# A change to a kernel

A Trainium2 kernel in Tile. Each change is traced through the code before it is run; then its result is given, and at the end why.

## The inputs

From the reference program:

~~~python
D_MODEL = 1024
BATCH = 1
SEQ = 1024
DEPTH = 1
CHUNK = 64
D_MIX = 2 * D_MODEL
SSD_WIDTH = D_MIX // 2
SSD_HEAD_DIM = 64
SSD_HEADS = SSD_WIDTH // SSD_HEAD_DIM
SSD_GROUPS = 2
SSD_STATE = 128
SSD_CONV = 4
SSD_XBC = SSD_WIDTH + 2 * SSD_GROUPS * SSD_STATE
ML_WIDTH = D_MIX - SSD_WIDTH
ML_HEADS = 8
ML_HEAD_DIM = ML_WIDTH // ML_HEADS
ML_CONV = 4
IN_COLS = (SSD_WIDTH + SSD_XBC + SSD_HEADS) + (4 * ML_WIDTH + 2 * ML_HEADS)
MOE_GROUPS = 4
EXPERTS_PER_GROUP = 8
N_EXPERTS = MOE_GROUPS * EXPERTS_PER_GROUP
TOP_K = 2
D_EXPERT = D_MODEL // 2
EPS = 1e-6
STAB_INIT = -1e30
HY_WIDTH = 512
HY_GROUPS = 8
HY_ORDER = 2
HY_EMB = 33
HY_BANDS = (HY_EMB - 1) // 2
HY_FILT_HIDDEN = 64
HY_FAST_DECAY = 0.3
HY_SLOW_DECAY = 1.5
HY_DECAY_TARGET = 1e-2
HY_MAX_DECAY = math.log(HY_DECAY_TARGET) / HY_FAST_DECAY
HY_MIN_DECAY = math.log(HY_DECAY_TARGET) / HY_SLOW_DECAY
HY_COLS = 3 * HY_WIDTH
RW_WIDTH = 512
RW_HEAD = 64
RW_HEADS = RW_WIDTH // RW_HEAD
RW_LORA_W = 64
def setup_inputs(seed=0):
    out = dict(first_inputs(seed))
    for name, value in second_inputs(seed + 1).items():
        if name != "x":
            out[name + "_2"] = value
    return out
def setup_inputs(seed=0):
    import zlib
    import numpy as np
    out = dict(_drawn_inputs(seed))
    spreads = {}
    factors = {'ssd_norm_w': 2.738,
     'ml_conv_b': 3.201,
     'ml_i_bias': 64.0,
     'ml_norm_w': 3.235,
     'router_g_b': 13.501,
     'router_e_b': 4.642,
     'rw_w2_2': 5.351,
     'rw_a0_2': 8.0,
     'rw_k_k_2': 25.177,
     'rw_k_a_2': 4.755,
     'rw_gn_w_2': 8.0,
     'rw_gn_b_2': 30.002,
     'ln1_b_2': 2.794,
     'ln2_b_2': 2.881,
     'norm2_w': 2.953,
     'hy_conv_b_2': 3.834,
     'hy_sin_freq_2': 3.174}
    for name, (base, spread) in spreads.items():
        noise = np.random.default_rng([zlib.crc32(name.encode()), seed]).standard_normal(out[name].shape)
        drawn = base * np.exp(spread * noise) if base else spread * noise
        out[name] = __import__('jax').numpy.asarray(drawn.astype(out[name].dtype))
    for name, factor in factors.items():
        out[name] = (out[name] * factor).astype(out[name].dtype)
    return out
~~~

## The kernel

This version passes the check below. Parts that the changes do not touch are left out, as marked.

~~~python
import math
from contextlib import ExitStack
import concourse.bass as bass
import concourse.tile as tile
from concourse import mybir
import concourse._compat as _compat
def _quiet(msg, *args, **kwargs):
    pass
_compat.warn_once_per_call_stack = _quiet
_compat.log.warn_once_per_call_stack = _quiet
try:
    bass.log.warn_once_per_call_stack = _quiet
# ... lines 13 to 23 left out
P = 128
D = 1024
# ... lines 26 to 36 left out
class Kern:
    def __init__(self, tc, I, out, dbg=None, stop=None):
        self.const_in = {n: a for n, a in I.items() if n.startswith("c_")}
        self.tc, self.nc, self.I, self.out = tc, tc.nc, I, out
        self.dbg = dbg or {}
        self.stop = stop
    def body(self):
        nc, tc = self.nc, self.tc
        with ExitStack() as ctx:
# ... lines 46 to 48 left out
            self.rp = ctx.enter_context(tc.tile_pool(reuse_waits="tile", name="route", bufs=1))
            self.consts()
            with tc.tile_pool(reuse_waits="tile", name="consts1", bufs=1) as cp1:
# ... lines 52 to 56 left out
                if self.stop == "moe":
                    for _ in self.fill:
                        pass
                    self.fill_pools.close()
# ... lines 61 to 90 left out
    def split(self, h, l, raw, scale=None, eng=None):
        nc = self.nc
        if scale is None:
            nc.scalar.copy(h, raw)
# ... lines 95 to 106 left out
    def strassen(self, pg, fr, wr, p, load, operand, first, tok=False, nC=3, pool=()):
# ... lines 108 to 110 left out
        if tok:
            half = lambda x: x
# ... lines 113 to 115 left out
        else:
            half = lambda x: x.rearrange("p k (m c) -> p k m c", m=2)
# ... lines 118 to 123 left out
        for op in (1, 2, 3, 6, 7, 4, 5) if first else (1, 2, 6, 7, 4, 5, 3):
            w = wr.tile([P, 2, 4, 256], F32R, name="sw")
            h, l = w[:, 0], w[:, 1]
            if op in (6, 3) and S2 is None:
                S2 = half(p.tile([P, 4, 256], F32, name="sS2", bufs=1))
# ... lines 129 to 132 left out
            self.split(half(h), half(l), {1: A11, 2: A12, 3: A12, 4: A22, 5: A21, 6: S2, 7: A11}[op],
                       eng=nc.gpsimd if op in pool else None)
            xh, xl = operand(op)
            for m, s in enumerate(st):
# ... lines 137 to 145 left out
                if op == 1:
                    U = s["U"] = p.tile([P, 512], F32, name="sU", bufs=2)
                    nc.scalar.copy(U, ps)
# ... lines 149 to 153 left out
                if first and op == 3:
                    nc.scalar.copy(C12, ps)
# ... lines 156 to 163 left out
    def rsqrt(self, pool, x, shape, name):
        nc = self.nc
        yi = pool.tile(shape, I32, name=name + "_y")
        t = pool.tile(shape, F32, name=name + "_t")
# ... lines 168 to 186 left out
    def rstd(self, pool, ss, n, eps, name, shape=(P, 1)):
        nc = self.nc
        r = pool.tile(list(shape), F32, name=name)
        nc.vector.tensor_scalar(r, ss, 1.0 / n, eps, op0=ALU.mult, op1=ALU.add)
        return self.rsqrt(pool, r, list(shape), name)
# ... lines 192 to 194 left out
    def block1(self):
        nc, tc, I, dp = self.nc, self.tc, self.I, self.dp
        w_in = I["w_in"][0]
        dt_ = lambda n, shape=(L, 1024): dp.tile(list(shape), F32, name=n)
# ... lines 199 to 204 left out
        self.ahead, self.ring, self.ahead_w = ExitStack(), [], []
        self.pieces = [(m, x, q) for e in range(33) for m, x in ((0, e), (1, e), (2, e - 1)) if 0 <= x < 32 for q in range(4)]
        cG = ExitStack()
# ... lines 208 to 211 left out
        with ExitStack() as cA:
            pst = cA.enter_context(tc.tile_pool(reuse_waits="tile", name="pst1", bufs=1, space=PSUM))
            pg = cA.enter_context(tc.tile_pool(reuse_waits="tile", name="pg", bufs=2, space=PSUM))
            with ExitStack() as cB:
                psm = cB.enter_context(tc.tile_pool(reuse_waits="tile", name="psm", bufs=1, space=PSUM))
                gm = self.ahead.enter_context(tc.tile_pool(reuse_waits="tile", name="gates2", bufs=1, side="right"))
# ... lines 218 to 225 left out
                cS = ExitStack()
                sp = cS.enter_context(tc.tile_pool(reuse_waits="tile", name="ssd", bufs=2, side="right"))
# ... lines 228 to 232 left out
                cS.close()
                nw = self.rp.tile([P, 16], F32, name="nw")
# ... lines 235 to 249 left out
                def out(y, x):
                    yh, yl = y
                    for half in range(2):
                        sl = slice(half * 512, half * 512 + 512)
# ... lines 254 to 266 left out
            pre = self.ahead.enter_context(tc.tile_pool(reuse_waits="tile", name="pre", bufs=1, side="right"))
            w2 = cG.enter_context(tc.tile_pool(reuse_waits="tile", name="wo2", bufs=1, side="right"))
# ... lines 269 to 277 left out
            self.LG = self.rp.tile([P, NT, 36], F32, name="LG")
# ... lines 279 to 281 left out
            for c in range(NT):
# ... lines 283 to 301 left out
                for q in range(2):
# ... lines 303 to 305 left out
                    nc.scalar.copy(h2T[:, q * 4:q * 4 + 4], pt)
# ... lines 307 to 310 left out
            cG.close()
# ... lines 312 to 330 left out
    def in_1(self, w_in, xs_d, z_d, v_d, o_d, bc_d, q_d, k_d, g_d):
        nc, tc, I = self.nc, self.tc, self.I
        with ExitStack() as cB:
# ... lines 334 to 340 left out
            with tc.tile_pool(reuse_waits="tile", name="xload", bufs=1, side="right") as xp:
# ... lines 342 to 352 left out
                for g in ((0, 1), (2, 3), (4, 5, 6, 7)):
# ... lines 354 to 358 left out
                    for n, c in enumerate(g):
                        j, cj, xt = c // 4, slice(c % 4 * P, c % 4 * P + P), xts[c]
                        nc.vector.scalar_tensor_tensor(xt, xt, r[:, n:n + 1], n1, op0=ALU.mult, op1=ALU.mult)
                        for i in range(2):
# ... lines 363 to 366 left out
                            nc.scalar.copy(b, pt)
# ... lines 368 to 397 left out
            def tokmajor(c0, dst, gate=0, first=False):
                for _, Cs in products(c0, True, first):
                    pass
                for m, C in enumerate(Cs):
                    for j in range(2):
                        pending.append(lambda C=C[:, j], t0=j * 512 + m * 256, j=j: stored(C, j, dst[t0:t0 + 256], gate))
            def stored(C, j, dst, gate):
                if gate == 2:
                    nc.scalar.activation(C, C, AF.Tanh, scale=0.5)
                elif gate == 1:
# ... lines 408 to 413 left out
            with tc.tile_pool(reuse_waits="tile", name="conv", bufs=1, side="right") as tp:
                cw = tp.tile([P, 28, 4], F32, name="cw")
                cb = tp.tile([P, 28], F32, name="cb")
# ... lines 417 to 431 left out
                def convolved(ct, x):
# ... lines 433 to 438 left out
                    else:
                        xst = us[:, ct % 2].rearrange("p (c n) -> p c n", c=NT)
                        for q in range(2):
# ... lines 442 to 445 left out
                            nc.scalar.copy(xst[:, q * 4:q * 4 + 4], pt)
# ... lines 447 to 455 left out
                def gates():
# ... lines 457 to 464 left out
                    for j, ops in enumerate((((1, 0), (2, 1)), ((5, 0), (1, 0), (3, 1)))):
# ... lines 466 to 468 left out
                        nc.scalar.copy(graw[:, j * 512:j * 512 + 512], ps[:32])
# ... lines 470 to 484 left out
    def carve(self, t):
        at = [0]
        def piece(shape):
            n = math.prod(shape)
            x = t[:, at[0]:at[0] + n]
            at[0] += n
            return x.rearrange("p (a b) -> p a b", b=shape[1]) if len(shape) == 2 else x
        return piece
    def ssd_gates(self, t, t2, psm, pt):
        nc, I = self.nc, self.I
# ... lines 495 to 501 left out
        for x, i in ((X[:, :, :16], 0), (self.igate, 16), (X[:, :, 16:], 24)):
            n = x.shape[2]
# ... lines 504 to 521 left out
        self.S = [None, None]
    def softplus(self, t, X, shape):
        nc = self.nc
        e = t(shape)
        nc.vector.scalar_tensor_tensor(e, X, -1.0, X, op0=ALU.mult, op1=ALU.max)
        nc.scalar.activation(e, e, AF.Exp, scale=-1.0)
        s = t(shape)
# ... lines 529 to 531 left out
        s2 = t(shape)
        nc.vector.tensor_tensor(s2, s, s, op=ALU.mult)
        p = t(shape)
# ... lines 535 to 541 left out
    def ssd_chunk(self, sp, psm, c, bc_d, xs_d, z_d, y_d):
# ... lines 543 to 546 left out
        for g in range(2):
# ... lines 548 to 581 left out
            if c < NT - 1:
# ... lines 583 to 587 left out
                nc.scalar.copy(bk, bp)
# ... lines 589 to 591 left out
                if c == 0:
                    nc.scalar.copy(Sn, stp)
# ... lines 594 to 604 left out
    def mlstm_gates(self, gp, mgt, psm):
        nc = self.nc
        def t1(shape, name):
            return (gp if name in ("Mrow", "mg", "dln", "cscale") else mgt).tile(shape, F32, name=name)
        iT = t1([8, L], "iT")
        lT = t1([8, L], "lT")
        for src, dst in ((self.igate, iT), (self.lf, lT)):
            for q in range(2):
# ... lines 613 to 615 left out
                nc.scalar.copy(dst[:, q * 512:q * 512 + 512], pt)
# ... lines 617 to 631 left out
        gd = t1([8, 4, NT], "gd")
# ... lines 633 to 660 left out
    def mlstm_chunk(self, mp, psm, c, q_d, k_d, v_d, yn_d):
# ... lines 662 to 676 left out
        for h0, n in ((0, 3), (3, 3), (6, 2)):
# ... lines 678 to 692 left out
            if c == 0:
                nc.scalar.copy(nd[:, hs], npx)
# ... lines 695 to 700 left out
            if Cn is not None:
# ... lines 702 to 710 left out
                if c == 0:
                    nc.scalar.copy(Cn[:, hs], cp_)
# ... lines 713 to 746 left out
    def route(self, rq, rp, psm):
        nc = self.nc
        def t1(shape, name, dt=F32):
            keep = name in ("idx", "eid", "pos", "tokk", "ovtab", "novi", "gcol")
            return (rq if keep else rp).tile(shape, dt, name=name)
        LG = self.LG
        ohg, gi, mg = self.first_max(rp, LG[:, :, :4], 4, "rg")
# ... lines 754 to 763 left out
        oh1, k1, m1 = self.first_max(rp, es, 8, "re")
        es2 = t1([P, NT, 8], "es2")
        nc.vector.scalar_tensor_tensor(es2, oh1, -BIG, es, op0=ALU.mult, op1=ALU.add)
        oh2, k2, m2 = self.first_max(rp, es2, 8, "rf")
        g = t1([P, 2, NT], "gate")
# ... lines 769 to 773 left out
        eid = t1([P, 2, NT], "eid")
        nc.vector.scalar_tensor_tensor(eid[:, 0], gi, 8.0, k1, op0=ALU.mult, op1=ALU.add)
        nc.vector.scalar_tensor_tensor(eid[:, 1], gi, 8.0, k2, op0=ALU.mult, op1=ALU.add)
        OH = t1([P, 2, NT, 32], "OH")
        for k in range(2):
            nc.vector.tensor_tensor(OH[:, k], self.iota[:, None, :32].to_broadcast([P, NT, 32]),
                                    eid[:, k, :, None].to_broadcast([P, NT, 32]), op=ALU.is_equal)
        cnt = t1([P, NT, 32], "cnt")
        nc.vector.tensor_tensor(cnt, OH[:, 0], OH[:, 1], op=ALU.add)
        pp = psm.tile([P, NT, 32], F32, name="pp", tag="s")
        nc.tensor.matmul(pp, self.up_strict, cnt, start=True, stop=True)
        pt = psm.tile([P, NT, 32], F32, name="ptt", tag="s")
        nc.tensor.matmul(pt, self.ones, cnt, start=True, stop=True)
        base = t1([P, NT + 1, 32], "base")
        nc.vector.memset(base[:, 0], 0.0)
        for j in range(NT):
            nc.vector.tensor_tensor(base[:, j + 1], base[:, j], pt[:, j], op=ALU.add)
        ne = base[:, NT]
        nc.vector.tensor_tensor(base[:, :NT], base[:, :NT], pp, op=ALU.add)
        pos = t1([P, 2, NT], "pos")
        tmp = t1([P, NT, 32], "rtmp")
        tok = t1([P, NT], "tokid")
        nc.gpsimd.iota(tok, pattern=[[P, NT]], base=0, channel_multiplier=1, allow_small_or_imprecise_dtypes=True)
        tokk = t1([P, 2, NT, 2], "tokk")
        for k in range(2):
            nc.vector.tensor_tensor(tmp, OH[:, k], base[:, :NT], op=ALU.mult)
            nc.vector.tensor_reduce(pos[:, k], tmp, axis=AX.X, op=ALU.add)
            nc.vector.tensor_copy(tokk[:, k, :, 0], tok)
            nc.vector.tensor_scalar(tokk[:, k, :, 1], g[:, k], 0.5, None, op0=ALU.mult)
        R = t1([P, 2, NT, 2, 32], "RK")
        for k in range(2):
            nc.vector.tensor_tensor(R[:, k], OH[:, k, :, None, :].to_broadcast([P, NT, 2, 32]),
                                    tokk[:, k, :, :, None].to_broadcast([P, NT, 2, 32]), op=ALU.mult)
        lp = psm.tile([P, 2, 32], F32, name="lst", tag="s")
        i = 0
        for t in range(NT):
            for k in range(2):
                po = rp.tile([P, P], F32, name="po", bufs=3)
                nc.vector.tensor_scalar(po, self.iota, pos[:, k, t:t + 1], None, op0=ALU.is_equal)
                nc.tensor.matmul(lp, po, R[:, k, t], start=i == 0, stop=i == 15)
                i += 1
        inv = t1([P, 32], "inv")
        nc.vector.tensor_scalar(inv, ne, self.pcol, float(1 << 20), op0=ALU.is_le, op1=ALU.mult)
        idx = t1([P, 32], "idx", I32)
        nc.vector.tensor_tensor(idx, lp[:, 0], inv, op=ALU.add)
        gcol = t1([P, 32], "gcol")
        nc.vector.tensor_copy(gcol, lp[:, 1])
        self.idx, self.gcol = idx, gcol
        NOV = 15
        ov = t1([P, 32], "ov")
        th = t1([P, 32, 7], "th")
        thr = t1([P, 7], "thr")
        nc.vector.tensor_scalar(thr, self.iota[:, 1:8], 128.0, None, op0=ALU.mult)
        nc.vector.tensor_tensor(th, ne[:, :, None].to_broadcast([P, 32, 7]),
                                thr[:, None, :].to_broadcast([P, 32, 7]), op=ALU.is_gt)
        nc.vector.tensor_reduce(ov, th, axis=AX.X, op=ALU.add)
        cum = t1([P, 32], "ovcum")
        nc.vector.tensor_tensor_scan(cum, self.ones[:, :32], ov, 0.0, op0=ALU.mult, op1=ALU.add)
        ovb = t1([P, 32], "ovb")
        nc.vector.tensor_tensor(ovb, cum, ov, op=ALU.subtract)
        A = t1([P, NOV, 32], "ovA")
        B = t1([P, NOV, 32], "ovB")
        jb = self.iota[:, :NOV, None].to_broadcast([P, NOV, 32])
        nc.vector.tensor_tensor(A, cum[:, None, :].to_broadcast([P, NOV, 32]), jb, op=ALU.is_gt)
        nc.vector.tensor_tensor(B, ovb[:, None, :].to_broadcast([P, NOV, 32]), jb, op=ALU.is_le)
        nc.vector.tensor_tensor(A, A, B, op=ALU.mult)
        tab = t1([P, 3, NOV], "ovtab")
        nc.vector.tensor_tensor(B, A, self.iota[:, None, :32].to_broadcast([P, NOV, 32]), op=ALU.mult)
        nc.vector.tensor_reduce(tab[:, 0], B, axis=AX.X, op=ALU.add)
        nc.vector.tensor_tensor(B, jb, ovb[:, None, :].to_broadcast([P, NOV, 32]), op=ALU.subtract)
        nc.vector.tensor_scalar(B, B, 1.0, 128.0, op0=ALU.add, op1=ALU.mult)
        nc.vector.tensor_tensor(B, B, A, op=ALU.mult)
        nc.vector.tensor_reduce(tab[:, 1], B, axis=AX.X, op=ALU.add)
        nc.vector.tensor_tensor(B, A, ne[:, None, :].to_broadcast([P, NOV, 32]), op=ALU.mult)
        nc.vector.tensor_reduce(tab[:, 2], B, axis=AX.X, op=ALU.add)
        nov = t1([P, NOV + 1], "novi", I32)
        nc.vector.tensor_copy(nov[:, :NOV], tab[:, 0])
        nc.vector.tensor_copy(nov[:, NOV:], cum[:, 31:])
        self.tab, self.nov, self.pos, self.eid, self.tokk, self.NOV = tab, nov, pos, eid, tokk, NOV
    def expert(self, ep, psm, pst, pg, gi, gate, wg, wu, wd, next_raw):
        nc = self.nc
        X = ep.tile([P, D], F32, name="X")
        nc.gpsimd.memset(X, 0.0)
        nc.gpsimd.indirect_dma_start(out=X, out_offset=None, in_=self.h2_d,
                                     in_offset=bass.IndirectOffsetOnAxis(ap=gi, axis=0),
                                     bounds_check=L - 1, oob_is_err=False)
        XTh = ep.tile([P, 8, P], F32R, name="XTh")
        XTl = ep.tile([P, 8, P], F32R, name="XTl")
        for q in range(2):
            pt = pst.tile([P, 4, P], F32, name="pt")
            for t in range(4):
                nc.tensor.transpose(pt[:, t], X[:, (q * 4 + t) * P:(q * 4 + t + 1) * P], self.ident)
            self.split(XTh[:, q * 4:q * 4 + 4], XTl[:, q * 4:q * 4 + 4], pt)
        def wload(w, q, down=False):
            shape = [P, D] if down else [P, 2, 512]
            eng = nc.gpsimd if q == 1 else nc.vector
            raw = next_raw(self.piece(w, q, down))
            h = ep.tile(shape, F32R, name="ewh", tag="ewh", bufs=4)
            l = ep.tile(shape, F32R, name="ewl", tag="ewl", bufs=4)
            self.split(h, l, raw, eng=eng)
            return h, l
        yield
        pgu = []
        for w in (wg, wu):
            ps = psm.tile([P, 512], F32, name="pgu", tag="s")
            for q in range(4):
                h, l = wload(w, q)
                for k in range(2):
                    for i, (a, b) in enumerate(((XTh, h), (XTh, l), (XTl, h))):
                        nc.tensor.matmul(ps, a[:, q * 2 + k], b[:, k], start=q == 0 and k == 0 and i == 0,
                                         stop=q == 3 and k == 1 and i == 2)
            pgu.append(ps)
            yield
        th = ep.tile([P, 512], F32, name="eth", bufs=1)
        nc.scalar.activation(th, pgu[0], AF.Tanh, scale=0.5)
        nc.vector.scalar_tensor_tensor(th, th, 1.0, pgu[0], op0=ALU.add, op1=ALU.mult)
        nc.vector.tensor_tensor(th, th, pgu[1], op=ALU.mult)
        Hh = ep.tile([P, 4, P], F32R, name="Hh", bufs=1)
        Hl = ep.tile([P, 4, P], F32R, name="Hl", bufs=1)
        pt = pst.tile([P, 4, P], F32, name="pt")
        for t in range(4):
            nc.tensor.transpose(pt[:, t], th[:, t * P:(t + 1) * P], self.ident)
        self.split(Hh, Hl, pt)
        yield
        py = pg.tile([P, D], F32, name="g", tag="g")
        for q in range(4):
            h, l = wload(wd, q, True)
            for half in range(2):
                sl = slice(half * 512, half * 512 + 512)
                for i, (a, b) in enumerate(((Hh, h), (Hh, l), (Hl, h))):
                    nc.tensor.matmul(py[:, sl], a[:, q], b[:, sl], start=q == 0 and i == 0, stop=q == 3 and i == 2)
        Y = ep.tile([P, D], F32, name="Y", bufs=1)
        nc.scalar.activation(Y, py, AF.Copy, scale=gate)
        nc.gpsimd.indirect_dma_start(out=self.x1_d, out_offset=bass.IndirectOffsetOnAxis(ap=gi, axis=0),
                                     in_=Y, in_offset=None, bounds_check=L - 1, oob_is_err=False,
                                     compute_op=ALU.add)
        yield
    def moe(self):
        nc, tc, I = self.nc, self.tc, self.I
        why = "counted on chip, within these bounds for any input"
        W = [I[n][0] for n in ("exp_w_gate", "exp_w_up", "exp_w_down")]
        with ExitStack() as cD:
            psm = cD.enter_context(tc.tile_pool(reuse_waits="tile", name="psm2", bufs=3, space=PSUM))
            pst = cD.enter_context(tc.tile_pool(reuse_waits="tile", name="pst2", bufs=1, space=PSUM))
            pg = cD.enter_context(tc.tile_pool(reuse_waits="tile", name="pg2", bufs=1, space=PSUM))
            rq = cD.enter_context(tc.tile_pool(reuse_waits="tile", name="routing", bufs=1))
            ep = cD.enter_context(tc.tile_pool(reuse_waits="tile", name="exp", bufs=2))
            pre = self.ahead.enter_context(tc.tile_pool(reuse_waits="tile", name="pre2", bufs=1, side="right"))
            self.load_ahead(pre, 11)
            with tc.tile_pool(reuse_waits="tile", name="routet", bufs=1, side="right") as rt:
                self.route(rq, rt, psm)
            own = [(ep, f"eraw{i}") for i in range(7)]
            ring = self.ring + own
            turn = len(self.ahead_w)
            def next_raw(_):
                nonlocal turn
                if not self.ahead_w:
                    self.load_piece(*ring[turn % len(ring)])
                    turn += 1
                return self.ahead_w.pop(0)
            def next_over(src):
                nonlocal turn
                turn += 1
                t = ep.tile(list(src.shape), F32, name="eraw", tag=own[turn % 7][1], bufs=1)
                nc.sync.dma_start(t, src)
                return t
            def start(e):
                x = self.expert(ep, psm, pst, pg, self.idx[:, e:e + 1], self.gcol[:, e:e + 1],
                                *(w[e] for w in W), next_raw)
                next(x)
                return x
            for e in range(32):
                if e == 8:
                    ring, turn = own, 0
                    self.ahead.close()
                    cF = self.fill_pools = ExitStack()
                    psf = cF.enter_context(tc.tile_pool(reuse_waits="tile", name="psf", bufs=2, space=PSUM, side="right"))
                    fp = cF.enter_context(tc.tile_pool(reuse_waits="tile", name="filt", bufs=1, side="right"))
                    fw = cF.enter_context(tc.tile_pool(reuse_waits="tile", name="filtw", bufs=2, side="right"))
                    fill = self.fill = self.hyena_filters(psf, fp, fw)
                if e >= 8:
                    next(fill, None)
                if e == 0:
                    now = start(0)
                ahead = start(e + 1) if e < 31 else None
                next(now)
                if e:
                    next(last)
                next(now)
                if e:
                    next(last)
                last, now = now, ahead
            next(last)
            next(last)
            n = nc.values_load(self.nov[0:1, self.NOV:], min_val=0, max_val=self.NOV,
                               skip_runtime_bounds_check_because=why)
            with tc.If(n > 0):
                with tc.For_i(0, n, 1) as i:
                    e = nc.values_load(self.nov[0:1, bass.ds(i, 1)], min_val=0, max_val=31,
                                       skip_runtime_bounds_check_because=why)
                    tb = ep.tile([P, 3], F32, name="otb")
                    for j in range(3):
                        nc.vector.tensor_copy(tb[:, j:j + 1], self.tab[:, j, bass.ds(i, 1)])
                    pm = ep.tile([P, 2, NT], F32, name="opm")
                    nc.vector.tensor_scalar(pm, self.pos, tb[:, 1:2], None, op0=ALU.subtract)
                    sel = ep.tile([P, 2, NT], F32, name="osel")
                    nc.vector.tensor_scalar(sel, self.eid, tb[:, 0:1], None, op0=ALU.is_equal)
                    R = ep.tile([P, 2, NT, 2], F32, name="oR")
                    nc.vector.tensor_tensor(R, self.tokk, sel[:, :, :, None].to_broadcast([P, 2, NT, 2]), op=ALU.mult)
                    lp = psm.tile([P, 2], F32, name="olst", tag="s")
                    for t in range(NT):
                        for k in range(2):
                            po = ep.tile([P, P], F32, name="opo")
                            nc.vector.tensor_scalar(po, self.iota, pm[:, k, t:t + 1], None, op0=ALU.is_equal)
                            nc.tensor.matmul(lp, po, R[:, k, t], start=t == 0 and k == 0, stop=t == 7 and k == 1)
                    inv = ep.tile([P, 1], F32, name="oinv")
                    nc.vector.tensor_tensor(inv, tb[:, 2:3], tb[:, 1:2], op=ALU.subtract)
                    nc.vector.tensor_scalar(inv, inv, self.pcol, float(1 << 20), op0=ALU.is_le, op1=ALU.mult)
                    ix = ep.tile([P, 1], I32, name="oix")
                    nc.vector.tensor_tensor(ix, lp[:, 0:1], inv, op=ALU.add)
                    gc = ep.tile([P, 1], F32, name="ogc")
                    nc.vector.tensor_copy(gc, lp[:, 1:2])
                    for _ in self.expert(ep, psm, pst, pg, ix, gc,
                                         *(w[bass.ds(e, 1)].rearrange("o k c -> (o k) c") for w in W), next_over):
                        pass
        self.dump("h2", self.h2_d)
    def combine(self, xh, xl):
        nc, tc, I = self.nc, self.tc, self.I
        with ExitStack() as c0:
# ... lines 1003 to 1026 left out
    def transpose_split(self, psm, x, xh, xl, c, tag="s"):
# ... lines 1028 to 1034 left out
    def hyena_filters(self, psm, p, w):
        nc, tc, I = self.nc, self.tc, self.I
# ... lines 1037 to 1057 left out
        for i in range(3):
            a = w.tile([64, L], F32, name="fa", tag="HR", bufs=1)
            n = w.tile([64, L], F32, name="fn", tag="HS", bufs=1)
            for half in range(2):
                sl = slice(half * 512, half * 512 + 512)
# ... lines 1063 to 1078 left out
        for o in range(2):
            for half in range(2):
                ch = slice(half * 256, half * 256 + 256)
# ... lines 1082 to 1118 left out
                for kb in range(2):
                    HS = w.tile([P, 4, 256], F32, name="HS", bufs=1)
                    ef, gd = self.dft(psm, w, Fh, Fl, sp, kb, "S")
# ... lines 1122 to 1124 left out
                    self.bf(HS[:, 2], h_[:, 0], gd[:, 0], ALU.subtract)
                    self.bf(HS[:, 3], h_[:, 0], gd[:, 0], ALU.add)
# ... lines 1127 to 1140 left out
    def dft(self, psm, w, Fh, Fl, z, kb, kind, rs=(0, 1)):
# ... lines 1142 to 1154 left out
        nc.scalar.copy(t, pss[1])
# ... lines 1156 to 1160 left out
    def block2(self, load_x2):
        nc, tc, I, dp = self.nc, self.tc, self.I, self.dp
        dt_ = lambda shape, name: dp.tile(shape, F32, name=name)
# ... lines 1164 to 1167 left out
        S = {n: dt_(sh, n) for n, sh in (
# ... lines 1169 to 1172 left out
        rp = self.b2p = self.stack.enter_context(tc.tile_pool(reuse_waits="tile", name="b2", bufs=1))
        self.WS = rp.tile([64, 2, 8, 16], F32, name="WS")
        with ExitStack() as cA:
# ... lines 1176 to 1180 left out
            self.fill_pools.close()
            wp = cA.enter_context(tc.tile_pool(reuse_waits="tile", name="w2", bufs=2))
            tp = cA.enter_context(tc.tile_pool(reuse_waits="tile", name="cv2", bufs=2))
# ... lines 1184 to 1186 left out
            cT = ExitStack()
            pst = cT.enter_context(tc.tile_pool(reuse_waits="tile", name="pst", bufs=1, space=PSUM))
            cp_ = ExitStack()
            psm = cp_.enter_context(tc.tile_pool(reuse_waits="tile", name="psm4", bufs=2, space=PSUM))
            ri = cp_.enter_context(tc.tile_pool(reuse_waits="tile", name="rwi", bufs=1))
            rk = cp_.enter_context(tc.tile_pool(reuse_waits="tile", name="rwk", bufs=1))
# ... lines 1193 to 1204 left out
                wh = wp.tile([P, 8, P], F32R, name="wh2")
# ... lines 1206 to 1211 left out
            def mix3(i):
                dst = tp.tile([P, L], F32, name="cv")
                ed = tp.tile([P, 1], F32, name="edge")
                add = nc.vector.scalar_tensor_tensor
                before, this, after = (ct[:, i, n:n + 1] for n in range(3))
                for sl, ps in proj(i * P if i < 12 else 1536 + (i - 12) * P):
# ... lines 1218 to 1220 left out
                    if a == 0:
                        nc.scalar.copy(ed, ps[:, 511:])
# ... lines 1223 to 1227 left out
            self.rwkv_prep(rk, ri, tp, psm, pst, mix3, S)
            cp_.close()
            cTab = ExitStack()
            tab2 = cTab.enter_context(tc.tile_pool(reuse_waits="tile", name="tab2", bufs=1, side="right"))
            cTab1 = ExitStack()
            tab1 = cTab1.enter_context(tc.tile_pool(reuse_waits="tile", name="tab1", bufs=1, side="right"))
            for i in range(12):
# ... lines 1235 to 1238 left out
                for mb in range(2):
# ... lines 1240 to 1243 left out
                    ev = tp.tile([P, 4, P], F32, name="cev", bufs=1)
                    nc.scalar.copy(ev, pt)
                    nc.scalar.dma_start((v_t if i < 4 else x1_t)[mb][:, :, (i % 4) * P:(i % 4 + 1) * P], ev)
            cT.close()
            c1 = ExitStack()
            psr = c1.enter_context(tc.tile_pool(reuse_waits="tile", name="psr", bufs=1, space=PSUM, side="right"))
            rc = c1.enter_context(tc.tile_pool(reuse_waits="tile", name="rwc", bufs=2, side="right"))
# ... lines 1251 to 1261 left out
            for i in range(16):
                t = tp.tile([P, L], F32, name="tgt", tag="cv")
# ... lines 1264 to 1267 left out
        with ExitStack() as c2:
            c2.callback(cTab.close)
            c2.callback(cTab1.close)
            cH = c2.enter_context(ExitStack())
# ... lines 1272 to 1274 left out
            cN = c2.enter_context(ExitStack())
# ... lines 1276 to 1288 left out
            c1.close()
            cTab1.close()
            m_d = self.rwkv_out(z_d, tg_d)
            cN.close()
            cH.close()
            cTab.close()
            self.block2_out(S["yr"], m_d, tg_d)
    def rwkv_prep(self, rk, ri, tp, psm, pst, mix3, S):
        nc, I = self.nc, self.I
# ... lines 1298 to 1300 left out
        w2 = rk.tile([P, 512], F32, name="rw2")
        a2 = rk.tile([P, 512], F32, name="ra2")
        for d in range(2):
            nc.sync.dma_start(w0[:, d], I["rw_w0_2"][0, d].rearrange("(t p) -> p t", p=P))
            nc.sync.dma_start(a0[:, d], I["rw_a0_2"][0, d].rearrange("(t p) -> p t", p=P))
        nc.sync.dma_start(w2, I["rw_w2_2"][0].rearrange("d r c -> (d r) c"))
        nc.sync.dma_start(a2, I["rw_a2_2"][0].rearrange("d r c -> (d r) c"))
        nc.vector.tensor_scalar(w0, w0, 0.5, None, op0=ALU.mult)
        nc.vector.tensor_scalar(a0, a0, 0.5, None, op0=ALU.mult)
        g2 = rk.tile([P, 512], F32, name="rg2", tag="kkn")
        nc.sync.dma_start(g2, I["rw_g2_2"][0])
        kkw = col("kkw", I["rw_k_k_2"][0])
        ka = col("ka", I["rw_k_a_2"][0])
        rkw = col("rkw", I["rw_r_k_2"][0].rearrange("h p -> (h p)"))
        kah = rk.tile([P, 4], F32, name="kah")
        nc.vector.tensor_scalar(kah, ka, 0.5, None, op0=ALU.mult)
        kac = rk.tile([P, 4], F32, name="kac")
        nc.vector.tensor_scalar(kac, ka, -0.5, 1.0, op0=ALU.mult, op1=ALU.add)
        rst = rk.tile([P, 513], F32, name="rst2")
        nc.vector.memset(rst, 1.0)
        nc.vector.memset(rst[:, ::64], 0.0)
        jm = rk.tile([P, 64], F32, name="jm", tag="n2x")
        nc.vector.tensor_copy(jm[0:64], self.jp[0:64, 0:64])
        nc.vector.tensor_copy(jm[64:128], self.jp[64:128, 64:128])
        gm = rk.tile([P, 2, 2, 64], F32, name="gmask")
        up, dn = slice(0, 64), slice(64, 128)
        rev = jm[:, ::-1]
        for d, (at, ra, sk, rk_) in enumerate((((jm[up], ALU.is_gt), (jm[up], ALU.is_ge), (jm[dn], ALU.is_gt), (jm[dn], ALU.is_ge)),
                                               ((jm[up], ALU.is_gt), (rev[up], ALU.is_ge), (rev[dn], ALU.is_lt), (jm[dn], ALU.is_le)))):
            nc.vector.tensor_scalar(gm[up, d, 0], at[0], 0.0, -1.0, op0=at[1], op1=ALU.mult)
            nc.vector.tensor_scalar(gm[up, d, 1], ra[0], 0.0, None, op0=ra[1])
            nc.vector.tensor_scalar(gm[dn, d, 0], sk[0], 0.0, None, op0=sk[1])
            nc.vector.tensor_scalar(gm[dn, d, 1], rk_[0], 0.0, None, op0=rk_[1])
        blk = rk.tile([P, P], F32, name="blk")
        nc.vector.memset(blk, 0.0)
        nc.vector.memset(blk[0:64, 0:64], 1.0)
        nc.vector.memset(blk[64:128, 64:128], 1.0)
        sel = rk.tile([P, 2], F32, name="sel")
        nc.vector.tensor_copy(sel[:, 0:1], blk[:, 0:1])
        nc.vector.tensor_copy(sel[:, 1:2], blk[:, 64:65])
        tw = rk.tile([P, L], F32, name="tw")
        wa = rk.tile([P, L], F32, name="wa")
        nc.scalar.activation(tw, mix3(12 + 12), AF.Tanh)
        nc.gpsimd.tensor_copy(wa, mix3(12 + 13))
        gd = rk.tile([P, 8, 4, 64], F32, name="gd", tag="AB", bufs=2).rearrange("p c a t -> p (c a t)")[:, :L]
        nc.scalar.activation(gd, mix3(12 + 14), AF.Tanh, scale=0.5)
        nc.vector.tensor_scalar(gd, gd, 0.5, 0.5, op0=ALU.mult, op1=ALU.add)
        for j in range(4):
            for half in range(2):
                sl = slice(half * 512, half * 512 + 512)
                ps = psm.tile([P, 512], F32, name="gps", tag="s")
                nc.tensor.matmul(ps, g2[:, j * P:(j + 1) * P], gd[:, sl], start=True, stop=True)
                ev = tp.tile([P, 512], F32, name="cev", bufs=1)
                nc.scalar.copy(ev, ps)
                nc.sync.dma_start(S["g"][j * P:(j + 1) * P, sl], ev)
        DC = math.exp(-0.5) / 2.0
        C3 = lambda a: a.rearrange("p (c t) -> p c t", t=64)
        selT = self._selT(rk, psm, sel)
        def normalised(k, j):
            kk = rk.tile([P, L], F32, name="kkn")
            nc.vector.tensor_scalar(kk, k, kkw[:, j:j + 1], None, op0=ALU.mult)
            pn = pst.tile([P, 8, 2], F32, name="pn", tag="pt")
            for half in range(2):
                sq = tp.tile([P, 512], F32, name="sq", tag="cev", bufs=1)
                nc.scalar.activation(sq, kk[:, half * 512:half * 512 + 512], AF.Square)
                for t in range(4):
                    nc.tensor.matmul(pn[:, half * 4 + t], sq[:, t * P:(t + 1) * P], sel, start=True, stop=True)
            n2 = rk.tile([P, 8, 2], F32, name="n2")
            nc.vector.tensor_scalar(n2, pn, 1e-24, None, op0=ALU.max)
            rs = self.rsqrt(rk, n2, [P, 8, 2], "rsk")
            for half in range(2):
                sl = slice(half * 512, half * 512 + 512)
                pr = pst.tile([2, 4, P], F32, name="pr", tag="pt")
                for t in range(4):
                    nc.tensor.transpose(pr[:, t], rs[:, half * 4 + t], self.ident)
                rr_ = tp.tile([2, 512], F32, name="rsr", tag="cev", bufs=1)
                nc.scalar.copy(rr_, pr.rearrange("p a b -> p (a b)"))
                pb = pst.tile([P, 512], F32, name="pb", tag="pt")
                nc.tensor.matmul(pb, selT, rr_, start=True, stop=True)
                nc.vector.tensor_tensor(kk[:, sl], kk[:, sl], pb, op=ALU.mult)
            nc.sync.dma_start(S["rkv"][3, j * P:(j + 1) * P], kk)
        def inputs(j):
            js = slice(j * P, (j + 1) * P)
            for i in (1, 0, 2):
                cv = mix3(12 + 4 * i + j)
                nc.scalar.dma_start(S["rkv"][i, js], cv)
                if i == 1:
                    normalised(cv, j)
            for q in range(2):
                pt = pst.tile([P, 4, P], F32, name="pt", tag="pt")
                for t in range(4):
                    nc.tensor.transpose(pt[:, t], cv[:, (q * 4 + t) * P:(q * 4 + t + 1) * P], self.ident)
                ev = tp.tile([P, 4, P], F32, name="cev", bufs=1)
                nc.scalar.copy(ev, pt)
                nc.scalar.dma_start(S["vt"][q * 512:q * 512 + 512, js].rearrange("(t p) n -> p t n", p=P), ev)
        def unit(j, hf, d):
            js = slice(j * P, (j + 1) * P)
            sl = slice(hf * 512, hf * 512 + 512)
# ... lines 1399 to 1408 left out
            E = rk.tile([P, 512], F32, name="E", bufs=2)
# ... lines 1410 to 1442 left out
            nc.vector.tensor_tensor(AB[:, :, 3], C3(A), C3(cw), op=ALU.mult)
            if d == 0:
                nc.gpsimd.tensor_copy(kds, A)
            else:
                nc.gpsimd.tensor_tensor(kds, kds, A, op=ALU.add)
            for h in range(2):
                nc.sync.dma_start(S["X"][d, cs, :64, j * 2 + h].rearrange("c p n -> p c n"),
                                  AB[h * 64:h * 64 + 64, :, 0:2].rearrange("p c a t -> p c (a t)"))
            if hf == 1:
                for h in range(2):
                    nc.sync.dma_start(self.WS[:, d, j * 2 + h], wsl[d][h * 64:h * 64 + 64])
            yield
            for q in range(2):
                SC = rk.tile([P, 4, 6, 64], F32, name="SC", bufs=2)
                qs = slice(hf * 8 + q * 4, hf * 8 + q * 4 + 4)
                for h in range(2):
                    hs = slice(h * 64, h * 64 + 64)
                    ps = psm.tile([P, 4, 2, 64], F32, name="nps", tag="s")
                    for c in range(4):
                        nc.tensor.matmul(ps[:, c], AB[hs, q * 4 + c, 2:].rearrange("p a t -> p (a t)"),
                                         AB[hs, q * 4 + c, :2], start=True, stop=True)
                    nc.vector.tensor_tensor(SC[:, :, 1:6:4] if h else SC[:, :, 0:4:3], ps,
                                            gm[:, d][:, None].to_broadcast([P, 4, 2, 64]), op=ALU.mult)
                pt = psm.tile([P, 4, P], F32, name="pt", tag="s")
                for c in range(4):
                    nc.tensor.transpose(pt[:, c], AB[:, q * 4 + c, 2:].rearrange("p a t -> p (a t)"), self.ident)
                nc.scalar.copy(SC[:, :, 2:5:2], pt.rearrange("p c (h n) -> p c h n", h=2))
                nc.sync.dma_start(S["SC"][d, qs, :, j].rearrange("c p n -> p c n"),
                                  SC[:, :, 2:].rearrange("p c a n -> p c (a n)"))
                nc.sync.dma_start(S["NA"][d, :, qs, j * 2:j * 2 + 2].rearrange("i c h t -> i c (h t)"),
                                  SC[0:64, :, :2].rearrange("i c h t -> i c (h t)"))
                for h in range(2):
                    nc.sync.dma_start(S["X"][d, qs, 64:, j * 2 + h, :64].rearrange("c i t -> i c t"),
                                      SC[64:128, :, h])
            if d == 1:
                nc.vector.scalar_tensor_tensor(kds, kds, rkw[:, j:j + 1], r, op0=ALU.mult, op1=ALU.mult)
                ps = psm.tile([P, 512], F32, name="bps", tag="s")
                nc.tensor.matmul(ps, blk, kds, start=True, stop=True)
                v = rk.tile([P, 512], F32, name="rv")
                nc.sync.dma_start(v, S["rkv"][2, js, sl])
                nc.vector.tensor_tensor(v, v, ps, op=ALU.mult)
                nc.sync.dma_start(S["bv"][js, sl], v)
            yield
        before, invs = None, [self.rwkv_inv(ri, psm, j, S) for j in range(4)]
        for n in range(16):
            j, hf, d = n // 4, n // 2 % 2, n % 2
            if n % 4 == 0:
                inputs(j)
            u = unit(j, hf, d)
            next(u)
            if before:
                next(before)
            before = u
            for lag in (4, 8, 99):
                if n >= lag and (n - lag) % 4 == 0:
                    next(invs[(n - lag) // 4], None)
        next(before)
        for inv in invs:
            for _ in inv:
                pass
    def _cols(self, pool, name, ap, n):
        t = pool.tile([P, n], F32, name=name)
        self.nc.sync.dma_start(t, ap.rearrange("(t p) -> p t", p=P))
        return t
    def _selT(self, pool, psm, sel):
        if getattr(self, "_selT_", None) is None:
            nc = self.nc
            ps = psm.tile([2, P], F32, name="selps", tag="s")
            nc.tensor.transpose(ps, sel, self.ident)
            t = pool.tile([2, P], F32, name="selT")
            nc.scalar.copy(t, ps)
            self._selT_ = t
        return self._selT_
    def rwkv_inv(self, rk, psm, j, S):
        nc = self.nc
        NA_d, H_d, HT_d = S["NA"], S["H"], S["HT"]
        U = rk.tile([P, 32, 32], F32, name="Ublk")
        Hh = rk.tile([P, 32, 32], F32, name="Hblk")
        p0 = lambda d, b, h: ((d * 2 + b) * 2 + h) * 16
        for d in range(2):
            for h in range(2):
                for b in range(2):
                    src = NA_d[d, b * 32:b * 32 + 32, :, j * 2 + h, b * 32:b * 32 + 32]
                    q = p0(d, b, h)
                    nc.sync.dma_start(U[q:q + 16], src.rearrange("i c t -> c i t"))
        nc.gpsimd.memset(Hh, 0.0)
        nc.gpsimd.memset(Hh.rearrange("p a b -> p (a b)")[:, ::33], 1.0)
        tmp = rk.tile([P, 16 * 16], F32, name="tmpH")
        for s in range(31):
            n, m = 31 - s, s + 1
            tv = tmp[:, :m * n].rearrange("p (m n) -> p m n", m=m)
# ... lines 1534 to 1542 left out
        TT = rk.tile([P, 2, 16, 64], F32, name="TT")
# ... lines 1544 to 1553 left out
        for h in range(2):
# ... lines 1555 to 1559 left out
            for d in range(2):
                nc.scalar.copy(W[ro[d]], ps[ro[d]])
# ... lines 1562 to 1564 left out
            for d in range(2):
                nc.scalar.copy(TT[ri[d], h, :, 32:], ps[ri[d]])
# ... lines 1567 to 1569 left out
    def rwkv_step(self, rc, psr, step, S):
# ... lines 1571 to 1592 left out
        for (SA, SC, UV, SV), x in zip(T, X):
# ... lines 1594 to 1596 left out
            nc.scalar.copy(UV[lo], up)
# ... lines 1598 to 1610 left out
    def chain_out(self, rc, psr, S):
        nc = self.nc
        lo = slice(0, 64)
        for d, c, SA, SC, UV, SV, X in self.chain_y:
# ... lines 1615 to 1619 left out
            nc.scalar.copy(Y, yp.rearrange("p h n -> p (h n)"))
            nc.scalar.dma_start(S["ytok"][d, c * 64:c * 64 + 64], Y)
        self.chain_y = []
    def hyena_mixer(self, FG, psm, hyp, hyw, v_t, x1_t, x2_T, z_d):
        zs = []
        for half in range(2):
            zt = hyp.tile([P, 8, 256], F32, name="zt")
            for b in range(2):
                self.nc.scalar.dma_start(zt[:, b * 4:b * 4 + 4], v_t[b][:, :, half * 256:half * 256 + 256])
            zs.append(zt)
        a, b = ([self.hyena(o, half, zs, psm, hyp, hyw, FG, x1_t, x2_T, z_d) for half in range(2)] for o in range(2))
# ... lines 1631 to 1634 left out
    def hyena(self, o, half, zs, psm, hyp, hyw, FG, x1_t, x2_T, z_d):
# ... lines 1636 to 1639 left out
        ch = slice(half * 256, half * 256 + 256)
        def dft(kb, cs):
# ... lines 1642 to 1651 left out
            for i in range(2):
                nc.scalar.copy(t[i], pss[i])
# ... lines 1654 to 1658 left out
        zt = zs[half]
        UV = hyp.tile([P, 2, 8, 256], F32, name="UV")
        for kb in range(2):
# ... lines 1662 to 1667 left out
            ef, gd = dft(kb, 1)
# ... lines 1669 to 1672 left out
            V(ZR[:, 2], ch_[:, 0], gd[:, 1], op=ALU.add)
            Q(ZR[:, 3], ch_[:, 0], gd[:, 1], op=ALU.subtract)
            V(ZS[:, 0], ef[:, 0], ef[:, 1], op=ALU.add)
            Q(ZS[:, 1], ef[:, 1], ef[:, 0], op=ALU.subtract)
            V(ZS[:, 2], ch_[:, 1], gd[:, 0], op=ALU.subtract)
            Q(ZS[:, 3], ch_[:, 1], gd[:, 0], op=ALU.add)
# ... lines 1679 to 1703 left out
        if o == 0:
            zt = zs[half] = hyp.tile([P, 8, 256], F32, name="zt")
# ... lines 1706 to 1718 left out
        else:
            for t in range(2):
                cht = half * 2 + t
# ... lines 1722 to 1755 left out
        nc, I = self.nc, self.I
# ... lines 1757 to 1808 left out
    def rwkv_out(self, yr_d, tg_d):
        nc, tc = self.nc, self.tc
        m_d = self.dp.tile([D, L], F32, name="m_d")
        with ExitStack() as c0:
            psm = c0.enter_context(tc.tile_pool(reuse_waits="tile", name="psm5", bufs=2, space=PSUM, side="right"))
            p = c0.enter_context(tc.tile_pool(reuse_waits="tile", name="out1", bufs=2, side="right"))
# ... lines 1815 to 1824 left out
    def block2_out(self, z_d, m_d, tg_d):
        nc, tc, I = self.nc, self.tc, self.I
        x3_d = self.dp.tile([L, D], F32, name="x3_d")
        with ExitStack() as c0:
            cM = c0.enter_context(ExitStack())
            mxp = cM.enter_context(tc.tile_pool(reuse_waits="tile", name="mixT", bufs=1))
            mh, ml = zip(*([mxp.tile([P, 8, 512], F32R, name=f"m{n}{i}") for n in "hl"] for i in range(2)))
            cW = c0.enter_context(ExitStack())
            wop = cW.enter_context(tc.tile_pool(reuse_waits="tile", name="wo3", bufs=1, side="right"))
            with ExitStack() as c3:
# ... lines 1835 to 1859 left out
            cF = c0.enter_context(ExitStack())
# ... lines 1861 to 1865 left out
            with ExitStack() as c3:
# ... lines 1867 to 1871 left out
                for c in range(NT):
# ... lines 1873 to 1884 left out
                    for i in range(2):
# ... lines 1886 to 1888 left out
                        nc.scalar.copy(B[i][j][:, :, cj], pt)
# ... lines 1890 to 1902 left out
            cW.close()
            h_d = self.ffn_hidden(cF, pg, mxp, xr, fr, X, {7: T3, 5: B12, 6: B11, 4: B21, 3: B22})
            cF.close()
            cM.close()
            self.ffn_down(pg, h_d, x3_d)
    def ffn_hidden(self, cF, pg, mxp, xr, fr, X, raw_x):
        nc, tc, I = self.nc, self.tc, self.I
# ... lines 1910 to 1912 left out
        x7 = cF.enter_context(tc.tile_pool(reuse_waits="tile", name="x7", bufs=1, side="right"))
# ... lines 1914 to 1923 left out
        for f in range(FF // 256):
            fs = slice(f * 256, f * 256 + 256)
            def load(pool):
                raw = pool.tile([P, 8, 512], F32, name="sraw")
                for i, n in enumerate(("gate", "up")):
# ... lines 1929 to 1940 left out
    def ffn_down(self, pg, h_d, x3_d):
        nc, tc, I = self.nc, self.tc, self.I
        wd, out = I["ffn_w_down_2"][0], self.out[0]
        V, Q = nc.vector.tensor_tensor, nc.gpsimd.tensor_tensor
        S = 3
        with ExitStack() as c0:
            p = c0.enter_context(tc.tile_pool(reuse_waits="tile", name="dout", bufs=4))
            r1 = c0.enter_context(tc.tile_pool(reuse_waits="tile", name="draw1", bufs=1))
            zp = c0.enter_context(tc.tile_pool(reuse_waits="tile", name="dz", bufs=10))
            ap = c0.enter_context(tc.tile_pool(reuse_waits="tile", name="dacc", bufs=1))
            r2 = c0.enter_context(tc.tile_pool(reuse_waits="tile", name="draw2", bufs=1))
            rp = lambda nm: r1 if nm in ("A00", "B00", "A10", "B10") else r2
            acc = {i: ap.tile([P, 4, 512], F32, name=f"acc{i}") for i in range(1, 8)}
            z = lambda dt=F32R: zp.tile([P, S, 512], dt, name="z")
            for n in range(3):
                A, B = {}, {}
                for t, src, nm in ((A, h_d, "A"), (B, wd, "B")):
                    for k, c in ((0, 0), (1, 0), (0, 1), (1, 1)):
                        x = rp(f"{nm}{k}{c}").tile([P, S, 512], F32, name=f"{nm}{k}{c}")
# ... lines 1960 to 1964 left out
                for op in (1, 2, 7, 5, 6, 4, 3):
# ... lines 1966 to 1982 left out
                    for t in range(4):
# ... lines 1984 to 1993 left out
                        elif n == 0:
                            nc.scalar.copy(a, ps)
# ... lines 1996 to 2001 left out
            for f in range(nk):
                for t, src, i in ((A, h_d, 0), (B, wd, 1)):
                    tag = f"{'AB'[i]}{f // 2}{f % 2}"
                    x = rp(tag).tile([P, 2, 512], F32, name="x", tag=tag)
                    nc.sync.dma_start(x, src[(k0 + f) * P:(k0 + f + 1) * P].rearrange("p (j c) -> p j c", j=2))
                    h = zp.tile([P, S, 512], F32R, name="z")
                    l = rp(last).tile([P, 2, 512], F32R, name="xl", tag=last)
                    last = tag
                    nc.scalar.copy(h[:, :2], x)
# ... lines 2011 to 2059 left out
def kernel(**inputs):
# ... lines 2061 to 2065 left out
    for name, a in {**inputs, **shape_constants()}.items():
        a = np.ascontiguousarray(a)
        arrays["in_" + name] = a
        aps[name] = nc.dram_tensor("in_" + name, a.shape, mybir.dt.from_np(a.dtype), kind="ExternalInput").ap()
# ... lines 2070 to 2074 left out
~~~

## The check

Each version is built for the chip and then run in the instruction-level simulator with its race detector on. The run must end, and the outputs must be finite and agree with the reference within bounds. A version can fail by a data race, a semaphore race, a deadlock, NaN or inf, wrong values, a read of memory that it has not written, or a refusal by the build. The simulator fills memory that was never written with NaN and refuses most reads of bytes that still belong to an earlier tile. Tile gives a tile its slot at its first write; tiles of one tag take their slots in the order in which the code first writes them, while other ready work may be reordered; a deadlock over slots is found when the kernel is built. The race detector takes semaphore waits and drains, with what follows from them, as order. Queue order serves between TensorE's matmuls and transposes, except in the row-tile case below; on another engine it does not order a compute instruction's write after an earlier compute instruction's read, whatever the distance. It also counts as data races, when nothing orders them, two engines on one PSUM bank and 32-partition quadrant, reads included; two matmuls from different row tiles of one tiling mode into one bank and quadrant; and two Pool instructions in which different Q7 cores both read or both write the same 16 partitions, the cores being counted from each operand's start partition. A wait on an engine's compute instruction covers its earlier compute instructions. Most reads of SBUF or PSUM bytes last written under another tensor's name are refused, padding included.

## Change 1, to the kernel above

~~~diff
--- before.py
+++ after.py
@@ -1345,14 +1345,6 @@
         gd = rk.tile([P, 8, 4, 64], F32, name="gd", tag="AB", bufs=2).rearrange("p c a t -> p (c a t)")[:, :L]
         nc.scalar.activation(gd, mix3(12 + 14), AF.Tanh, scale=0.5)
         nc.vector.tensor_scalar(gd, gd, 0.5, 0.5, op0=ALU.mult, op1=ALU.add)
-        for j in range(4):
-            for half in range(2):
-                sl = slice(half * 512, half * 512 + 512)
-                ps = psm.tile([P, 512], F32, name="gps", tag="s")
-                nc.tensor.matmul(ps, g2[:, j * P:(j + 1) * P], gd[:, sl], start=True, stop=True)
-                ev = tp.tile([P, 512], F32, name="cev", bufs=1)
-                nc.scalar.copy(ev, ps)
-                nc.sync.dma_start(S["g"][j * P:(j + 1) * P, sl], ev)
         DC = math.exp(-0.5) / 2.0
         C3 = lambda a: a.rearrange("p (c t) -> p c t", t=64)
         selT = self._selT(rk, psm, sel)
@@ -1483,11 +1475,22 @@
                 nc.vector.tensor_tensor(v, v, ps, op=ALU.mult)
                 nc.sync.dma_start(S["bv"][js, sl], v)
             yield
+        def gate():
+            for j in range(4):
+                for half in range(2):
+                    sl = slice(half * 512, half * 512 + 512)
+                    ps = psm.tile([P, 512], F32, name="gps", tag="s")
+                    nc.tensor.matmul(ps, g2[:, j * P:(j + 1) * P], gd[:, sl], start=True, stop=True)
+                    ev = tp.tile([P, 512], F32, name="cev", bufs=1)
+                    nc.scalar.copy(ev, ps)
+                    nc.sync.dma_start(S["g"][j * P:(j + 1) * P, sl], ev)
         before, invs = None, [self.rwkv_inv(ri, psm, j, S) for j in range(4)]
         for n in range(16):
             j, hf, d = n // 4, n // 2 % 2, n % 2
             if n % 4 == 0:
                 inputs(j)
+            if n == 0:
+                gate()
             u = unit(j, hf, d)
             next(u)
             if before:
~~~

### Trace

1. The diff, hunk by hunk.
- Hunk 1 removes the gate loop from its place after `gd` is formed: eight matmuls reading `g2` (pool `rk`, tag "kkn") and `gd` (pool `rk`, tag "AB", bufs=2), PSUM tiles `gps` (pool `psm`, tag "s", bufs=2), SBUF tiles `ev` (pool `tp`, tag "cev", bufs=1), eight stores to `S["g"]`.
- Hunk 2 puts the same loop into `gate()` and calls it once, at `n == 0`, after `inputs(0)` and before `unit(0, 0, 0)`. Shapes, indices and engines are unchanged; only the position in program order moves.

2. The instructions themselves. Each trip runs `nc.tensor.matmul(ps, g2[:, j * P:(j + 1) * P], gd[:, sl], start=True, stop=True)`. Trip j=0, half=0 reads `g2` columns 0..127 and `gd` columns 0..511. Trip j=1, half=1 reads columns 128..255 and 512..1023. Trip j=3, half=1 reads columns 384..511 and 512..1023. The output is [128, 512] fp32, 2 KiB per partition, one bank, with `start=True` on a single matmul. `nc.scalar.copy(ev, ps)` is ScalarE reading PSUM, and the DMA reads SBUF. All operands are legal. The names `j`, `sl`, `ps`, `ev` are local to `gate()`, so the outer `j` used by `unit(j, hf, d)` keeps its value 0.

3. What now runs between the writes of `g2` and `gd` and their reads? Before the change, nothing but the loop itself followed the `gd` lines. After the change, `_selT` and all of `inputs(0)` come first. The lifetimes of `g2` and `gd` therefore stretch over `inputs(0)`, and each tag they hold needs checking against the tiles written in that stretch.

4. The slot of `g2`. The pool is opened with `rk = cp_.enter_context(tc.tile_pool(reuse_waits="tile", name="rwk", bufs=1))`. The tile is `g2 = rk.tile([P, 512], F32, name="rg2", tag="kkn")`, with no `bufs` argument, so tag "kkn" has one slot. Its first write is `nc.sync.dma_start(g2, I["rw_g2_2"][0])`, early in `rwkv_prep`. The slot is released only when every accessor of `g2` is done, and the last one is the matmul of trip j=3, half=1 in `gate()`.

5. Who else uses tag "kkn"? In `normalised`: `kk = rk.tile([P, L], F32, name="kkn")`. The kernel's own usage shows that a name serves as the tag when none is given: `sq` and `rr_` carry `tag="cev"` to join the tiles declared `name="cev"`, and `g2` borrows a tag in that style. So `kk` shares the single slot with `g2`; the slot is sized for the larger, [128, L] fp32. Its first write is `nc.vector.tensor_scalar(kk, k, kkw[:, j:j + 1], None, op0=ALU.mult)`.

6. Running `n = 0` by hand. `inputs(0)` loops `for i in (1, 0, 2)`. The first trip has i=1: `cv = mix3(12 + 4 + 0)` = `mix3(16)`, then `normalised(cv, 0)`. The first write of `kk` needs the "kkn" slot, which `g2` holds. So the `kk` write waits for all eight gate matmuls. In the original order those matmuls came before `inputs(0)` and the wait was met. Now they come later in program order. Since other ready work may be reordered, this alone is not a cycle: can the eight gate matmuls be pulled ahead of `normalised`?

7. The "cev" tag decides that. It has one slot (`bufs=1` on every declaration), and tiles of one tag are first written in the order the code writes them. The new order on "cev" for `n = 0` is:
- `sq` half 0, `sq` half 1 (in `normalised`);
- `rr_` half 0, `rr_` half 1;
- `ev` q=0, `ev` q=1 (transposes at the end of `inputs`);
- gate `ev` number 0 to 7.
The first of these is written by `nc.scalar.activation(sq, kk[:, half * 512:half * 512 + 512], AF.Square)`, which reads `kk`. So gate `ev` number 0 cannot be written before `sq` half 0, and `sq` half 0 cannot be written before `kk` is.

8. Can the matmuls all finish without their evacuation? `psm` is opened as `name="psm4", bufs=2, space=PSUM`, so tag "s" has two slots. Gate matmul 0 takes one slot, matmul 1 takes the other at best. Matmul 2 (j=1, half=0) needs a free slot, which needs `nc.scalar.copy(ev, ps)` of trip 0 to have read `gps` 0. That copy is the first write of gate `ev` number 0. At most two of the eight matmuls can run before a "cev" slot is granted to a gate `ev`. Whether `proj` inside `mix3` also draws on tag "s" is in lines left out; the count above does not depend on it.

9. The chain put together:
- the write of `kk` waits for the release of `g2` (tag "kkn", one slot);
- the release of `g2` waits for gate matmuls 2 to 7;
- gate matmul 2 waits for a "s" slot, freed by the copy into gate `ev` 0;
- the copy into gate `ev` 0 waits for its turn on "cev", behind `sq` half 0;
- the write of `sq` half 0 reads `kk`, so it waits for the write of `kk`.
The chain returns to its start. Every link is either a data dependence or a slot rule, none depends on timing, so no reordering of ready work breaks it. This is a deadlock over slots, which is found when the kernel is built.

10. The slot of `gd`, tag "AB", bufs=2. `gd` takes one slot. The `AB` tile of `unit` is declared in lines left out. `gate()` is called before `unit(0, 0, 0)`, so all reads of `gd` still precede the first `AB` write in program order, and `inputs(0)` as printed declares no "AB" tile. No second cycle arises from this tag.

11. Tag "cv". `gd` is computed from `mix3(12 + 14)` by `nc.scalar.activation(gd, mix3(12 + 14), AF.Tanh, scale=0.5)`, which did not move; the gate loop reads `gd`, not the "cv" tile, and declares no "cv" tile, so the order of first writes on "cv" is as before.

12. The removed block carried no explicit semaphores; its waits were the tile dependences on `g2`, `gd`, "s" and "cev", which move with it. `S["g"]` is still written in full, rows 0..511 in four blocks and both column halves, inside `rwkv_prep`. Its readers are in lines left out. Pool sizes are unchanged, since no new tag or shape appears.

13. Weighing. Operands, values and space are untouched by the move. The one fault found is the cycle of step 9 through tags "kkn", "s" and "cev". It holds on every schedule and is met at build, before any simulated read or race check could fire. It rests on printed lines: `bufs=1` of `rwk`, `bufs=2` of `psm4`, `bufs=1` of "cev". The forecast is a deadlock over slots reported by the build.

Verdict before the run: it deadlocks (chance of passing: 4 in 100).

### Result

The version deadlocked.

~~~text
DeadlockException: Deadlock detected!
Tile Hblk_19163 (needed by I-19172, InstMemset from kernel.py::1531) is waiting for a slot of tag 'Hblk' (without tag= or offset=, a tile's tag is its name) of pool 'rwi' (bufs=1); all of that tag's slots are held by Hblk_18491.
Tile TT_20072 (needed by I-20075, InstMemset from kernel.py::1550) is waiting for a slot of tag 'TT' (without tag= or offset=, a tile's tag is its name) of pool 'rwi' (bufs=1); all of that tag's slots are held by TT_19241.
Tile kkn_17621 (needed by I-17622, InstTensorScalarPtr from kernel.py::1353) is waiting for a slot of tag 'kkn' (without tag= or offset=, a tile's tag is its name) of pool 'rwk' (bufs=1); all of that tag's slots are held by rg2_17311.
Tile gps_17831 (needed by I-17832, InstMatmult from kernel.py::1483) is waiting for a slot of tag 's' of pool 'psm4' (bufs=2); all of that tag's slots are held by gps_17821, gps_17826.
Tile rv_18486 (needed by I-18487, InstDMACopy from kernel.py::1474) is waiting for a slot of tag 'rv' (without tag= or offset=, a tile's tag is its name) of pool 'rwk' (bufs=1); all of that tag's slots are held by rv_18055.
Tile lps_17982 (needed by I-17983, InstMatmult from kernel.py::1407) is waiting for a slot of tag 'l' of pool 'psm4' (bufs=1); all of that tag's slots are held by lps_17978.
Tile E_17977 (needed by I-17980, InstActivation from kernel.py::1404) is waiting for a slot of tag 'E' (without tag= or offset=, a tile's tag is its name) of pool 'rwk' (bufs=2); all of that tag's slots are held by E_17870, E_17897.
Tile cv_18134 (needed by I-18167, InstActivation from kernel.py::1219) is waiting for a slot of tag 'cv' (without tag= or offset=, a tile's tag is its name) of pool 'cv2' (bufs=2); all of that tag's slots are held by cv_17554, cv_17738.
[cut]
~~~

## Trying a fix

Step 9 found this cycle: kkn_17621 waits for tag 'kkn' (bufs=1), held by rg2_17311, while gps_17831 waits behind gps_17821 and gps_17826. The message is cut. `g2` needs a slot first reused after `gate()`; tag "rv" is the same size and costs no space.

~~~diff
--- before.py
+++ after.py
@@ -1308,5 +1308,5 @@
         nc.vector.tensor_scalar(w0, w0, 0.5, None, op0=ALU.mult)
         nc.vector.tensor_scalar(a0, a0, 0.5, None, op0=ALU.mult)
-        g2 = rk.tile([P, 512], F32, name="rg2", tag="kkn")
+        g2 = rk.tile([P, 512], F32, name="rg2", tag="rv")
         nc.sync.dma_start(g2, I["rw_g2_2"][0])
         kkw = col("kkw", I["rw_k_k_2"][0])
~~~

`kk` no longer waits for `g2`, so `inputs(0)` can finish and the gate copies get their turn on "cev". The first `rv` tile is written in `unit(0, 0, 1)`, after every gate matmul in program order, so its wait can be met. Both tiles are [P, 512] fp32, so the space total stays the same. The remaining risk is a left-out use of "rv" before `gate()`, which is unlikely, since the printed stretch declares none. Chance of passing: 93 in 100.

The patched version passed the check.

The run confirms that `gate()` can stay behind `inputs(0)` once `g2` leaves tag "kkn"; the patched version was not run on a chip. The patch cures the fault for the check and keeps the whole change. It adds one wait: the first `rv` load must now wait for the gate matmuls. The forecast's "unlikely" left-out use of "rv" was a guess, and the pass shows only that no such use makes the version fail the check.

## Why change 1 failed

The rule that decides the case is that tiles of one tag take their slots in the order in which the code first writes them, while a one-slot tag gives its slot on only after the last use of its holder. The order of first writes comes from the check's terms, and the message shows the held slots. Before the change the gate loop stood ahead of `inputs(0)`, so its `ev` tiles came first on "cev" and `g2` was released before `kk` was written.

On a chip. The build stops while the instructions are being ordered, so no program exists and nothing reaches a chip.

The trace in hindsight. The forecast of a deadlock was right. Steps 7 to 9 decided it and hold. The message confirms step 5's inference that a name serves as tag, step 6's wait and step 8's count. It leaves open whether `proj` draws on "s". The patched version passes with the "cev" order, the two "s" slots and the "AB" tag unchanged, which bears out step 10 and shows that breaking the "kkn" link is enough. Step 12's readers of `S["g"]` are left out, but the pass gives no sign of trouble there.

To carry over. When a block is moved later, list the tags that its input tiles borrow and check whether the stretch it now crosses first writes a tile that needs a slot they hold; on a one-slot tag, any tile of that tag does. Then test whether the moved block can finish first, given its PSUM slot count and the code order on its evacuation tag.
